# A change to a kernel

A Trainium2 kernel in raw Bass. Each change is traced through the code before it is run; then its result is given, and at the end why.

## The inputs

From the reference program:

~~~python
D_MODEL = 2048
BATCH = 1
SEQ = 256
DEPTH = 1
CHUNK = 64
HEAD_DIM = 64
D_MIX = D_MODEL
A_WIDTH = D_MIX // 4
B_WIDTH = D_MIX // 4
C_WIDTH = D_MIX // 4
D_WIDTH = D_MIX - A_WIDTH - B_WIDTH - C_WIDTH
A_HEADS = A_WIDTH // HEAD_DIM
B_HEADS = B_WIDTH // HEAD_DIM
C_HEADS = C_WIDTH // (2 * HEAD_DIM)
A_DECAY_LORA = 64
A_ICLR_LORA = 64
A_GATE_LORA = 128
B_LEFT_CHUNKS = 8
B_BAND = (B_LEFT_CHUNKS + 1) * CHUNK
REL_CLIP = 128
T5_BUCKETS = 32
T5_MAX_DIST = 128
Q_BLOCK = 128
CONV_WIDTH = 3
N_GROUPS = 4
EXPERTS_PER_GROUP = 8
N_EXPERTS = N_GROUPS * EXPERTS_PER_GROUP
TOP_K_IN_GROUP = 2
EXPERT_HIDDEN = 256
RMS_EPS = 1e-6
RWKV_GN_EPS = 64e-5
SUBLN_EPS = 1e-5
NEG_INF = -1e30
A_COLS = 3 * A_WIDTH + A_DECAY_LORA + A_ICLR_LORA + A_GATE_LORA
B_COLS = 3 * B_WIDTH
C_COLS = 3 * C_WIDTH
D_COLS = 3 * D_WIDTH
IN_COLS = A_COLS + B_COLS + C_COLS + D_COLS
kernel_name = "hybrid_parallel_heads_streaming_encoder"
~~~

The reference program's inputs, by name, type and shape:

~~~text
x: float32 [1, 256, 2048]
w_in: float32 [1, 2048, 6400]
w_out: float32 [1, 2048, 2048]
norm_mix: float32 [1, 2048]
norm_ffn: float32 [1, 2048]
norm_final: float32 [2048]
rwkv_mu: float32 [1, 1792]
rwkv_w0: float32 [1, 512]
rwkv_w2: float32 [1, 64, 512]
rwkv_a0: float32 [1, 512]
rwkv_a2: float32 [1, 64, 512]
rwkv_g2: float32 [1, 128, 512]
rwkv_k_k: float32 [1, 512]
rwkv_k_a: float32 [1, 512]
rwkv_r_k: float32 [1, 8, 64]
rwkv_gn_w: float32 [1, 512]
rwkv_gn_b: float32 [1, 512]
band_rel_bias: float32 [1, 8, 257]
t5_rel_bias: float32 [32, 4]
diff_lambda_q1: float32 [1, 64]
diff_lambda_k1: float32 [1, 64]
diff_lambda_q2: float32 [1, 64]
diff_lambda_k2: float32 [1, 64]
diff_subln_w: float32 [1, 128]
conv_w: float32 [1, 3, 512]
router_group_w: float32 [1, 2048, 4]
router_group_b: float32 [1, 4]
router_expert_w: float32 [1, 2048, 32]
router_expert_b: float32 [1, 32]
expert_w_gate: float32 [1, 32, 2048, 256]
expert_w_up: float32 [1, 32, 2048, 256]
expert_w_down: float32 [1, 32, 256, 2048]
~~~

## The kernel

This version passes the check below. Parts that the changes do not touch are left out, as marked.

~~~python
from contextlib import ExitStack
import math
import numpy as np
import concourse.bass as bass
from concourse import mybir
P = 128
SEQ, DM = 256, 2048
NM = SEQ // P
KT = DM // P
CH = 64
HD = 64
AW = DM // 4
AT = AW // P
A_COLS = 3 * AW + 64 + 64 + 128
IN_COLS = A_COLS + 9 * AW
U = 256
UA, UX = A_COLS // U, 3 * AW // U
NU_IN = IN_COLS // U
NU_OUT = DM // U
NGR, NEX, EH = 4, 8, 256
NS = 4
NW = 6
CAP = 64
NPAIR = NEX // 2
ROUNDS = SEQ // CAP
REL = 128
T5B = 32
SPAN = SEQ + P
NEG = -1e30
LAM_INIT = 0.8 - 0.6 * math.exp(-0.3 * 0)
DECAY_C = math.exp(-0.5)
def t5_onehot():
    starts = [(-255, 15), (-90, 14), (-63, 13), (-45, 12), (-31, 11), (-22, 10), (-15, 9), (-11, 8),
              (-7, 7), (-6, 6), (-5, 5), (-4, 4), (-3, 3), (-2, 2), (-1, 1), (0, 0), (1, 17), (2, 18),
              (3, 19), (4, 20), (5, 21), (6, 22), (7, 23), (8, 24), (12, 25), (16, 26), (23, 27),
              (32, 28), (46, 29), (64, 30), (91, 31)]
    t = np.zeros((T5B, SPAN), np.float32)
    for n, (r, b) in enumerate(starts):
        end = starts[n + 1][0] if n + 1 < len(starts) else SPAN - 255
        t[b, r + 255:min(end, SPAN - 255) + 255] = 1.0
    return t
def constants():
# ... lines 43 to 54 left out
    before = i < j
    slot = np.broadcast_to(np.arange(P), (P, P))
    down = np.broadcast_to(np.arange(NEX, 0, -1), (P, NEX))
    parts = [ident, ident[::-1], gram.reshape(P, -1), levels[:, 0], levels_t.reshape(P, -1), headones,
             before, slot, down]
    return np.concatenate([np.asarray(a, np.float32) for a in parts], 1)
def build(nc, A, out):
    f32, i32 = mybir.dt.float32, mybir.dt.int32
    ALU, ACT, AX = mybir.AluOpType, mybir.ActivationFunctionType, mybir.AxisListType.X
    ctx = ExitStack()
    with ctx:
        def sb(name, shape, dt=f32):
            return ctx.enter_context(nc.sbuf_tensor(name, shape, dt))
        def sem(name):
            return ctx.enter_context(nc.semaphore(name))
        ring = sb("ring", [P, NS, KT * U])
        KB = 256
        arena = sb("arena", [P, 123 * KB + 64])
        arena_base = nc.sbuf_base - (123 * KB + 64) * 4
        def at_r(name, kb, *shape):
            return nc.alloc_sbuf_tensor_at(name, [P] + list(shape), mybir.dt.float32r,
                                           offset=arena_base + int(kb * 1024))
        def at(kb, *shape):
            n = int(np.prod(shape))
            v = arena[:, int(kb * KB):int(kb * KB) + n]
            names = " ".join(f"d{i}" for i in range(len(shape)))
            if len(shape) == 1:
                return v
            return v.rearrange(f"p ({names}) -> p {names}", **{f"d{i}": s for i, s in enumerate(shape) if i})
# ... lines 84 to 95 left out
        AR = at(73, AT, 2, SEQ)
        nat = at(81, 3, NM, AW)
        NK = at(32, 16, 2, 2, P)
        X, XT = at(64, 16, P), at(93, 16, P)
        CT = at(101, 4, P)
        T1 = at(103, 2, 4, P)
        Gs, Us = at(103, 8, HD), at(105, 8, HD)
        S = [at(101, AT, 2 * HD), at(70, AT, 2 * HD)]
# ... lines 104 to 110 left out
        EX = at(78, 2, 2, 3 * P)
        PT = at(84, 2, 3, P)
# ... lines 113 to 128 left out
        NCONST = 14 * P + NEX
        const = sb("const", [P, NCONST])
        o = 0
        def cut(n):
            nonlocal o
            o += n
            return const[:, o - n:o]
# ... lines 136 to 140 left out
        headones, before, slot_ix = cut(P), cut(P), cut(P)
# ... lines 142 to 179 left out
        bank = [ctx.enter_context(nc.psum_tensor(f"bank{i}", [P, 512], f32)) for i in range(8)]
        K, PJ = bank[:6], bank[6:]
        rel_dram = nc.dram_tensor("rel_scratch", [8, 512], f32)
        t5_dram = nc.dram_tensor("t5_scratch", [4, SPAN], f32)
# ... lines 184 to 190 left out
        names = """logit_dif exp_done goh_done h_half oB_ev oC_ev lam_exp masked owo_used ohi_done olo_done
# ... lines 192 to 196 left out
            rt_ps rank_ps route_done dconv low_used high_used sel_done ga_ps
            ga_ev coef_ps coef_ev th_done h_done hT_ps hT_ev yg_act yg_dve selT_ps selT_ev sct_ps sct_ev go""".split()
        s = {n: sem(n) for n in names}
        class Steps:
            def __init__(self, eng, own):
                self.eng, self.own, self.count = eng, own, {}
            def __call__(self, ins, signal=None):
                g = signal if signal is not None else self.own
                self.count[g] = self.count.get(g, 0) + 1
                ins.then_inc(g, 1)
                self.eng.wait_ge(g, self.count[g])
# ... lines 208 to 212 left out
        NFRONT = NU_IN + NU_OUT
        NU_GROUP = 3 * NEX
        assert NU_GROUP % NW == 0
        NUQ = 12
        NSP = len(osplit)
        NAUX = 8
        def unit_bytes(k):
            return 32 if k % NUQ < 8 else 16
        def landed(k):
            return sum(unit_bytes(n) for n in range(k % NW, k + 1, NW))
        LAND = [landed(NU_GROUP - NW + i) for i in range(NW)]
        def slot(n):
            return n % NS
        def unit_ap(n):
            return ring[:, slot(n), :]
# ... lines 228 to 234 left out
        def bc(v, n=P):
            return bass.AP(v.tensor, v.offset, [[0, n]] + [list(a) for a in v.ap])
        def cols(v):
            return v.rearrange("l (t p) -> p (l t)", p=P)
        NCH, ITEMS = 4, 12
        def maps(i):
            return 2 if i < NCH else 1
        def mx_count(i):
            return 3 * sum(maps(n) for n in range(i + 1))
        @block.sync
        def _(sp):
            for m in range(NM):
                sp.dma_start(xs[:, m, :], x_v[m]).then_inc(x_ld[m], 16)
            for n in range(NFRONT):
                if n >= NS:
                    if n - NS < NU_IN:
                        sp.wait_ge(s["units_used"], n - NS + 1)
                    else:
                        sp.wait_ge(s["olo_done"], 2 * (n - NS + 1 - NU_IN))
                dst = unit_ap(n).rearrange("p (t c) -> p t c", t=KT)
                if n < NU_IN:
                    src = w_in_v[:, :, order[n] * U:(order[n] + 1) * U]
                else:
                    src = w_out_v[:, :, (n - NU_IN) * U:(n - NU_IN + 1) * U]
                sp.dma_start(dst, src).then_inc(ring_ld[slot(n)], 16)
# ... lines 260 to 263 left out
            def group(i, g):
                for k in range(NU_GROUP):
# ... lines 266 to 275 left out
                    if u < 8:
# ... lines 277 to 279 left out
                        sp.dma_start(d[:, 1], wu_v[g][h][u // 4][:, :, cols_]).then_inc(ld, 16)
                    else:
                        sp.dma_start(dst.rearrange("p (a n) -> p a n", a=2),
                                     wd_v[g][h][(u - 8) // 2][u % 2]).then_inc(ld, 16)
# ... lines 284 to 295 left out
        NPAR = 18
        @block.gpsimd
        def _(pool):
# ... lines 299 to 310 left out
            def rsqrt(t):
                pool.wait_ge(s["var_ready"], step.count.get(s["rstd_done"], 0) + 1)
                half = mhalf[:, 0:1]
                if len(t.shape) == 3:
                    half = half.unsqueeze(2)
                step(nc.gpsimd.tensor_tensor(t, t, half.to_broadcast(list(t.shape)), ALU.pow), s["rstd_done"])
# ... lines 317 to 353 left out
            for l in range(1, 6):
                for q in range(4):
                    n = (l - 1) * 4 + q
                    if n == 0:
                        pool.wait_ge(s["gram_ev"], 16)
                    else:
                        pool.wait_ge(s["t1_ps"], n)
                    src = NK[:, 4 * q:4 * q + 4, 0, 0, :]
# ... lines 362 to 386 left out
        def _(act):
            step = Steps(act, act_)
            A_ = nc.scalar.activation
            def copy(dst, src, signal=None, **kw):
                step(A_(dst, src, ACT.Copy, **kw), signal)
# ... lines 392 to 396 left out
            def evac(n, dst, **kw):
                act.wait_ge(s["units_used"], n + 1)
                copy(dst, PJ[n % 2][:, :].rearrange("p (a b) -> p a b", a=2), s["pj_evac"], **kw)
# ... lines 400 to 436 left out
            for i in range(20):
# ... lines 438 to 441 left out
                if i % 4 == 3:
                    u = i // 4
                    evac(nB + u, B_dst[u], scale=HD ** -0.5 if u < 2 else 1.0)
            evac(nB + 5, B_dst[5])
            for c in range(4):
                pb = CH * (c % 2)
                act.wait_ge(s["g_ps"], c + 1)
                copy(Gs[pb:pb + CH], K[0][pb:pb + CH, :].rearrange("p (h v) -> p h v", h=8), s["gs_ev"])
                evac(nC + c, C_dst[c], scale=HD ** -0.5 if c < 2 else 1.0)
            for i in (4, 5):
                evac(nC + i, C_dst[i])
            for m in range(NM):
                act.wait_ge(s["yt_ps"], m + 1)
                copy(yT[:, 0:4, m * P:(m + 1) * P], K[4 + m][:, :].rearrange("p (c n) -> p c n", c=4), s["yt_ev"])
            def exps(i):
                for j in range(maps(i)):
                    for m in range(NM):
                        act.wait_ge(s["mx_done"], mx_count(i))
                        lo, hi = P * m, P * m + P * (m + 1)
                        if i >= 2:
                            act.wait_ge(s["pt_ps"], i - 1)
                        step(A_(EX[:, i % 2, j, lo:hi], K[2 * (i % 2) + j][:, lo:hi], ACT.Exp,
                                bias=nmx[:, i % 2, j, m:m + 1], accum_out=rsum[:, i % 2, j, m:m + 1]), s["ex_done"])
            def pt_copy(i):
                act.wait_ge(s["pt_ps"], i + 1)
                if i >= 2:
                    act.wait_ge(s["o_ps"], i - 1)
                copy(PT[:, i % 2], K[4][:, 0:3 * P].rearrange("p (a b) -> p a b", a=3), s["pt_ev"])
            def out_squares(i):
                act.wait_ge(s["o_ps"], i + 1)
                if i >= 1:
                    act.wait_ge(s["yc_done"], i)
                for m in range(NM):
                    step(A_(th_junk[:, 0:P], PJ[i % 2][:, m * P:(m + 1) * P], ACT.Square,
                            accum_out=cst[:, m, 0:1]), s["osq_done"])
            def out_copy(i):
                act.wait_ge(s["oT_ps"], i + 1)
                copy(yT[:, 8 + i, :], K[5][:, 0:SEQ], s["oC_ev"])
            th_junk = at(72, P)
            exps(0)
            for i in range(ITEMS):
                if i + 1 < ITEMS:
                    exps(i + 1)
                pt_copy(i)
                if 0 <= i - 1 < NCH:
                    out_squares(i - 1)
                if 0 <= i - 2 < NCH:
                    out_copy(i - 2)
            act.wait_ge(s["oB_ev"], 8)
            for t in range(0, 4 * AT, 4):
                step(A_(yTr[:, 0, t:t + 4, :], yT[:, t:t + 4, :], ACT.Copy), s["yhi_done"])
            for i in range(2 * NU_OUT):
                n = NU_IN + i // 2
                act.wait_ge(ring_ld[slot(n)], 16 * (n // NS + 1))
                if i >= NSP:
                    act.wait_ge(s["owo_used"], i - NSP + 1)
                step(A_(osplit[i % NSP][:, 0, :], unit_ap(n)[:, (i % 2) * (KT * U // 2):(i % 2 + 1) * (KT * U // 2)],
                        ACT.Copy), s["ohi_done"])
            for b in range(8):
                act.wait_ge(s["xt2_ps"], b + 1)
                copy(xT[:, 2 * b:2 * b + 2, :], bank[b][:, :].rearrange("p (t n) -> p t n", t=2), s["xt2_ev"])
            act.wait_ge(s["logit_dif"], 1)
            step(A_(e_dif[:, :, 0:NGR], e_dif[:, :, 0:NGR], ACT.Exp), s["exp_done"])
            act.wait_ge(s["logit_dif"], 2)
            step(A_(e_dif[:, :, NGR:], e_dif[:, :, NGR:], ACT.Exp), s["exp_done"])
            act.wait_ge(s["route_done"], 1)
            def selT_copy(q, par):
                act.wait_ge(s["selT_ps"], q + 1)
                A_(SelT[:, par], bank[1][:, 0:2 * P].rearrange("p (m n) -> p m n", m=2),
                   ACT.Copy).then_inc(s["selT_ev"], 1)
            def xg_copy(q, par, b, bk):
                act.wait_ge(s["ga_ps"], q * 4 + (b + 1))
                A_(xg[:, par, 4 * b:4 * b + 4, :], bk[:, :].rearrange("p (t n) -> p t n", t=4),
                   ACT.Copy).then_inc(s["ga_ev"], 1)
            def group(i):
                for h in range(2):
                    q = i * 2 + h
                    def tanh(st_):
                        for n in ("low_used", "high_used"):
                            act.wait_ge(s[n], i * NU_GROUP + (NW + NUQ * h + 4 * st_ + 4))
                        A_(th[:, st_, :], bank[2 + st_][:, 0:EH], ACT.Tanh, scale=0.5).then_inc(s["th_done"], 1)
                    def hT_copy(st_):
                        act.wait_ge(s["hT_ps"], q * 2 + (st_ + 1))
                        A_(hT[:, st_], bank[0][:, 0:2 * P].rearrange("p (a b) -> p a b", a=2),
                           ACT.Copy).then_inc(s["hT_ev"], 1)
                    tanh(0)
                    hT_copy(0)
                    selT_copy(q + 1, (h + 1) % 2)
                    tanh(1)
                    xg_copy(q + 1, (h + 1) % 2, 0, bank[1])
                    xg_copy(q + 1, (h + 1) % 2, 1, bank[0])
                    xg_copy(q + 1, (h + 1) % 2, 2, bank[1])
                    hT_copy(1)
                    xg_copy(q + 1, (h + 1) % 2, 3, bank[1])
                    for n in ("low_used", "high_used"):
                        act.wait_ge(s[n], i * NU_GROUP + (NW + NUQ * (h + 1)))
                    for n in range(2):
                        A_(yg[:, n * 512:(n + 1) * 512], bank[4 + n][:, :], ACT.Copy).then_inc(s["yg_act"], 1)
            act.sem_inc(s["hT_ev"], 1)
            selT_copy(0, 0)
            for b in range(4):
                xg_copy(0, 0, b, bank[(b + 1) % 2])
            with act.Fori(0, NGR) as j:
                group(j)
            more = act.value_load(ovi[0:1, 0:1], min_val=0, max_val=1)
            with act.If(more):
                with act.Fori(1, ROUNDS) as r:
                    with act.Fori(0, NGR) as j:
                        group(r * NGR + j)
        @block.tensor
        def _(pe):
            MM = nc.tensor.matmul
            def T(dst, src):
                return nc.tensor.transpose(dst, src, ident)
            pe.wait_ge(const_ld, 16)
            for b in range(8):
                for m in range(NM):
                    if b == 0:
                        pe.wait_ge(s["xs_done"], m + 1)
                    for t in (2 * b, 2 * b + 1):
                        ins = T(bank[b][:, (t % 2) * SEQ + m * P:(t % 2) * SEQ + (m + 1) * P], xs[:, m, t::KT])
                ins.then_inc(s["xt_ready"], 1)
            pe.wait_ge(s["xt_done"], 8)
            def project(n, natural=False):
                pe.wait_ge(ring_ld[slot(n)], 16 * (n // NS + 1))
                if n >= 2:
                    pe.wait_ge(s["pj_evac"], n - 1)
                w = unit_ap(n).rearrange("p (t c) -> p t c", t=KT)
                for h in range(2):
                    for t in range(KT):
                        a, b = (xT[:, t, h * P:(h + 1) * P], w[:, t, :]) if natural else \
                            (w[:, t, h * P:(h + 1) * P], xT[:, t, :])
                        ins = MM(PJ[n % 2][:, h * U:(h + 1) * U], a, b, start=t == 0, stop=t == KT - 1)
                ins.then_inc(s["units_used"], 1)
            for n in range(UA + 2):
                project(n)
                if n == 2:
                    pe.wait_ge(par_ld, 16 * NPAR)
                    MM(K[0][0:4, 0:SPAN], t5t[:, :], t5h, start=True, stop=True).then_inc(s["t5_ps"], 1)
            pe.wait_ge(s["t5_ev"], 1)
            pe.wait_ge(s["tanhA"], 2)
            for c in range(AT):
                MM(K[c // 2][:, (c % 2) * SEQ:(c % 2 + 1) * SEQ], lora[0:64, c * P:(c + 1) * P], mA[0:64, 12, :],
                   start=True, stop=True)
                MM(K[2 + c // 2][:, (c % 2) * SEQ:(c % 2 + 1) * SEQ], lora[64:128, c * P:(c + 1) * P],
                   mA[64:128, 12, :], start=True, stop=True)
            pe.wait_ge(s["sgA"], 1)
            for m in range(NM):
                ins = MM(K[4 + m][:, :], mA[:, 13, m * P:(m + 1) * P], g2[:, :], start=True, stop=True)
            ins.then_inc(s["lora_ps"], 1)
            project(UA + 2)
            pe.wait_ge(s["kr_done"], 1)
            pe.wait_ge(s["lora_ev"], 8)
            for c in range(AT):
                ins = MM(K[c // 2][:, (c % 2) * SEQ:(c % 2 + 1) * SEQ], headones, kmod[:, c, :], start=True, stop=True)
            ins.then_inc(s["kkn_ps"], 1)
            for n in range(UA + 3, UA + 6):
                project(n)
            pe.wait_ge(s["prep_done"], 1)
            pe.wait_ge(s["g_ev"], 2)
            for m in range(NM):
                for c in range(AT):
                    ins = MM(K[5][:, m * 8 + 2 * c:m * 8 + 2 * c + 2], mA[:, 4 + c, m * P:(m + 1) * P],
                             headones[:, 0::HD], start=True, stop=True)
            ins.then_inc(s["bon_ps"], 1)
            pe.wait_ge(s["bon_ev"], 1)
            for i, src in enumerate((bh, kh, mA[:, 8:12, :])):
                for m in range(NM):
                    for c in range(AT):
                        ins = T(K[2 * i + m][:, c * P:(c + 1) * P], src[:, c, m * P:(m + 1) * P])
                    ins.then_inc(s["nat_ps"], 1)
            for pr in range(16):
# ... lines 614 to 616 left out
                if pr < 4:
                    pe.wait_ge(s["nat_ev"], pr + 1)
                else:
                    pe.wait_ge(s["gram_ev"], pr - 3)
                MM(K[pr % 4][:, 0:2 * P], bh[rows, c, tok], AR[rows, c, :, tok], start=True, stop=True)
# ... lines 622 to 633 left out
            def t1(i):
                q = i % 4
                pe.wait_ge(s["ct_done"], i + 1)
                pe.wait_ge(s["n_ev"], 4)
                if i >= 4:
                    pe.wait_ge(s["xu_ev"], 2 * (i - 3))
                if i >= 2:
                    pe.wait_ge(s["t1_ev"], i - 1)
                for k in range(4):
                    ins = MM(K[i % 2][:, k * P:(k + 1) * P], CT[:, k, :], X[:, 4 * q + k, :], start=True, stop=True)
                ins.then_inc(s["t1_ps"], 1)
            def xu(i):
                q = i % 4
                pe.wait_ge(s["t1_ev"], i + 1)
                if i >= 1:
                    pe.wait_ge(s["xu_ev"], 2 * i)
                for k in range(4):
                    MM(K[2][:, k * P:(k + 1) * P], XT[:, 4 * q + k, :], T1[:, i % 2, k, :], start=True, stop=True)
                for k in range(4):
                    ins = MM(K[3][:, k * P:(k + 1) * P], T1[:, i % 2, k, :], XT[:, 4 * q + k, :], start=True, stop=True)
                ins.then_inc(s["xu_ps"], 1)
# ... lines 655 to 668 left out
                def keys_of(h):
                    return slice(HD * (h % 2), HD * (h % 2) + HD)
# ... lines 671 to 712 left out
            def operands(i, j):
                if i >= NCH:
                    h = i - NCH
                    rows, c = slice(HD * (h % 2), HD * (h % 2) + HD), h // 2
                    return qB[rows, c, :], kB[rows, c, :], biasB[:, h, :]
                rows = slice(HD * j, HD * j + HD)
                return qC[rows, i, :], kC[rows, i, :], biasC[:, i, :]
            def scores(i):
                for j in range(maps(i)):
                    q_, k_, bias_ = operands(i, j)
                    b_ = K[2 * (i % 2) + j]
                    if i >= 2:
                        pe.wait_ge(s["ex_done"], mx_count(i - 2) // 3 * 2)
                    MM(b_[:, 0:P], flip, bias_[:, 0:P], start=True, stop=False)
                    MM(b_[:, 0:P], q_[:, 0:P], k_[:, 0:P], start=False, stop=True)
                    MM(b_[:, P:3 * P], flip, bias_[:, P:3 * P], start=True, stop=False)
                    ins = MM(b_[:, P:3 * P], q_[:, P:2 * P], k_, start=False, stop=True)
                ins.then_inc(s["sc_ps"], 1)
            def transpose_probs(i):
                pe.wait_ge(s["pn_done"], i + 1)
                if i >= 1:
                    pe.wait_ge(s["pt_ev"], i)
                for k in range(3):
                    ins = T(K[4][:, k * P:(k + 1) * P], EX[:, i % 2, 0, k * P:(k + 1) * P])
                ins.then_inc(s["pt_ps"], 1)
            def values(i):
# ... lines 739 to 744 left out
                if i < NCH:
# ... lines 746 to 748 left out
                    MM(bk[:, P:2 * P], pt[:, 2, :], v_[:, 1, :], start=False, stop=True).then_inc(s["o_ps"], 1)
                else:
                    h = i - NCH
                    o_, v_ = bk[HD * (h % 2):HD * (h % 2) + HD, :], vB[:, :, h * HD:(h + 1) * HD]
# ... lines 753 to 755 left out
            def transpose_out(i):
                pe.wait_ge(s["yc_done"], i + 1)
                if i >= 1:
                    pe.wait_ge(s["oC_ev"], i)
                for m in range(NM):
                    ins = T(K[5][:, m * P:(m + 1) * P], yc[:, m, :])
                ins.then_inc(s["oT_ps"], 1)
# ... lines 763 to 789 left out
                            MM(o_, yTr[:, 0, tt, tok], w[:, 0, t, :], start=tt == 0, stop=False)
                            MM(o_, yTr[:, 0, tt, tok], w[:, 1, t, :], start=False, stop=False)
                            ins = MM(o_, yTr[:, 1, tt, tok], w[:, 0, t, :], start=False, stop=tt == KT - 1)
                    ins.then_inc(s["owo_used"], 1)
            pe.wait_ge(s["wo_ev"], NU_OUT)
            for b in range(8):
                for m in range(NM):
                    if b == 0:
                        pe.wait_ge(s["xn2_done"], m + 1)
                    for t in (2 * b, 2 * b + 1):
                        ins = T(bank[b][:, (t % 2) * SEQ + m * P:(t % 2) * SEQ + (m + 1) * P], xn2[:, m, t::KT])
                ins.then_inc(s["xt2_ps"], 1)
            pe.wait_ge(s["xt2_ev"], 8)
            pe.wait_ge(par2_ld, 16 * 4)
            for m in range(NM):
                for t in range(KT):
                    ins = MM(bank[0][:, m * 36:(m + 1) * 36], xT[:, t, m * P:(m + 1) * P], rw[:, t, :],
                             start=t == 0, stop=t == KT - 1)
            ins.then_inc(s["rt_ps"], 1)
            pe.wait_ge(s["goh_done"], 1)
            R = bank[1]
            MM(R[:, 0:NP16], before, pm[:, 0, :], start=True, stop=True)
            MM(R[:, NP16:2 * NP16], ones[:, :], pm[:, 0, :], start=True, stop=False)
            MM(R[:, NP16:2 * NP16], before, pm[:, 1, :], start=False, stop=True)
            MM(R[:, 2 * NP16:3 * NP16], ones[:, :], pm[:, 0, :], start=True, stop=False)
            MM(R[:, 2 * NP16:3 * NP16], ones[:, :], pm[:, 1, :], start=False, stop=True).then_inc(s["rank_ps"], 1)
            def sel_transpose(q):
                pe.wait_ge(s["sel_done"], q + 1)
                for m in range(NM):
                    ins = T(bank[1][:, m * P:(m + 1) * P], Sel[:, m, :])
                ins.then_inc(s["selT_ps"], 1)
            def coefs(hq):
                for a in range(2):
                    for m in range(NM):
                        ins = MM(bank[0][CAP * a:CAP * a + CAP, 0:2], Sel[:, m, CAP * a:CAP * a + CAP],
                                 cw8[:, m, 4 * hq + 2 * a:4 * hq + 2 * a + 2], start=m == 0, stop=m == NM - 1)
                    ins.then_inc(s["coef_ps"], 1)
            def gather(b, bk):
                for k in range(4):
                    t = 4 * b + k
                    for m in range(NM):
                        ins = MM(bk[:, k * P:(k + 1) * P], xn2[:, m, t::KT], Sel[:, m, :], start=m == 0,
                                 stop=m == NM - 1)
                ins.then_inc(s["ga_ps"], 1)
            def scatter(par, n, m, bk):
                MM(bk[:, :], SelT[:, par, m, :], yg[:, n * 512:(n + 1) * 512], start=True,
                   stop=True).then_inc(s["sct_ps"], 1)
            def group(i):
                for h in range(2):
                    q = i * 2 + h
                    nxt, prv = (h + 1) % 2, (h + 1) % 2
                    def gate_up(st_, c):
                        k = NUQ * h + 4 * st_ + c
                        pe.wait_ge(moe_ld[k % NW], i * LAND[k % NW] + landed(k))
                        w = wslot[k % NW].rearrange("p (k a t n) -> p k a t n", k=2, a=2, t=4)
                        for t in range(4):
                            for a, used in enumerate(("low_used", "high_used")):
                                ins = MM(bank[2 + st_][CAP * a:CAP * a + CAP, :], xg[:, h, 4 * c + t, CAP * a:CAP * a + CAP],
                                         w[:, :, a, t, :], start=c == 0 and t == 0, stop=c == 3 and t == 3)
                                if t == 3:
                                    ins.then_inc(s[used], 1)
                    def hidden(st_):
                        pe.wait_ge(s["h_done"], q * 2 + (st_ + 1))
                        for k in range(2):
                            ins = T(bank[0][:, k * P:(k + 1) * P], hb[:, st_, k * P:(k + 1) * P])
                        ins.then_inc(s["hT_ps"], 1)
                    def down(st_, k):
                        kk = NUQ * h + 8 + 2 * st_ + k
                        pe.wait_ge(moe_ld[kk % NW], i * LAND[kk % NW] + landed(kk))
                        w = wslot[kk % NW].rearrange("p (a n) -> p a n", a=2)
                        for n in range(4):
                            for a, used in enumerate(("low_used", "high_used")):
                                ins = MM(bank[4 + n][CAP * a:CAP * a + CAP, :], hT[:, st_, k, CAP * a:CAP * a + CAP],
                                         w[:, a, n * 512:(n + 1) * 512], start=st_ == 0 and k == 0,
                                         stop=st_ == 1 and k == 1)
                                if n == 3:
                                    ins.then_inc(s[used], 1)
                    gate_up(0, 0)
                    gate_up(0, 1)
                    pe.wait_ge(s["yg_act"], q * 2 + 1)
                    pe.wait_ge(s["selT_ev"], q + 1)
                    pe.wait_ge(s["hT_ev"], q * 2 + 1)
                    pe.wait_ge(s["ga_ev"], q * 4 + 4)
                    scatter(prv, 0, 0, bank[0])
                    scatter(prv, 0, 1, bank[1])
                    gate_up(0, 2)
                    pe.wait_ge(s["yg_act"], q * 2 + 2)
                    pe.wait_ge(s["sct_ev"], q * 8 + 1)
                    scatter(prv, 1, 0, bank[0])
                    pe.wait_ge(s["sct_ev"], q * 8 + 2)
                    scatter(prv, 1, 1, bank[1])
                    gate_up(0, 3)
                    pe.wait_ge(s["yg_dve"], q * 2 + 1)
                    pe.wait_ge(s["sct_ev"], q * 8 + 3)
                    scatter(prv, 2, 0, bank[0])
                    pe.wait_ge(s["sct_ev"], q * 8 + 4)
                    scatter(prv, 2, 1, bank[1])
                    gate_up(1, 0)
                    pe.wait_ge(s["sct_ev"], q * 8 + 5)
                    hidden(0)
                    gate_up(1, 1)
                    pe.wait_ge(s["yg_dve"], q * 2 + 2)
                    pe.wait_ge(s["sct_ev"], q * 8 + 6)
                    scatter(prv, 3, 0, bank[1])
                    pe.wait_ge(s["hT_ev"], q * 2 + 2)
                    scatter(prv, 3, 1, bank[0])
                    gate_up(1, 2)
                    pe.wait_ge(s["sct_ev"], q * 8 + 7)
                    sel_transpose(q + 1)
                    pe.wait_ge(s["sct_ev"], q * 8 + 8)
                    coefs(nxt)
                    gate_up(1, 3)
                    pe.wait_ge(s["selT_ev"], q + 3)
                    gather(0, bank[1])
                    down(0, 0)
                    pe.wait_ge(s["coef_ev"], q + 2)
                    gather(1, bank[0])
                    pe.wait_ge(s["ga_ev"], q * 4 + 5)
                    gather(2, bank[1])
                    down(0, 1)
                    pe.wait_ge(s["ga_ev"], q * 4 + 6)
                    hidden(1)
                    pe.wait_ge(s["ga_ev"], q * 4 + 7)
                    gather(3, bank[1])
                    pe.wait_ge(s["hT_ev"], q * 2 + 3)
                    down(1, 0)
                    down(1, 1)
            pe.sem_inc(s["low_used"], NW)
            pe.sem_inc(s["high_used"], NW)
            sel_transpose(0)
            coefs(0)
            pe.wait_ge(s["selT_ev"], 2)
            gather(0, bank[1])
            pe.wait_ge(s["coef_ev"], 1)
            gather(1, bank[0])
            for b in (2, 3):
                pe.wait_ge(s["ga_ev"], b - 1)
                gather(b, bank[(b + 1) % 2])
            with pe.Fori(0, NGR) as j:
                group(j)
            more = pe.value_load(ovi[0:1, 0:1], min_val=0, max_val=1)
            with pe.If(more):
                with pe.Fori(1, ROUNDS) as r:
                    with pe.Fori(0, NGR) as j:
                        group(r * NGR + j)
            q = more * (2 * NGR * (ROUNDS - 1)) + 2 * NGR
            pe.wait_ge(s["yg_act"], q * 2 + 2)
            pe.wait_ge(s["yg_dve"], q * 2 + 2)
            for i in range(8):
                if i >= 2:
                    pe.wait_ge(s["sct_ev"], q * 8 + (i - 1))
                scatter(1, i // 2, i % 2, bank[i % 2])
        @block.vector
        def _(v):
            step = Steps(v, dve)
            V = nc.vector
            TT, TS, STT = V.tensor_tensor, V.tensor_scalar, V.scalar_tensor_tensor
            def norm(src, dst, gain, junk, m, signal=None):
                step(V.tensor_tensor_reduce(junk, src, src, 1.0, 0.0, ALU.mult, ALU.add, st[:, m:m + 1]))
                step(TS(st[:, m:m + 1], st[:, m:m + 1], 1.0 / DM, 1e-6, ALU.mult, ALU.add), s["var_ready"])
                v.wait_ge(s["rstd_done"], step.count[s["var_ready"]])
                step(STT(dst, src, st[:, m:m + 1], gain, ALU.mult, ALU.mult), signal)
            for m in range(NM):
                v.wait_ge(x_ld[m], 16)
                if m == 0:
                    v.wait_ge(gain_ld, 16)
                norm(xs[:, m, :], xs[:, m, :], gain1, junk1, m, s["xs_done"])
            v.wait_ge(par_ld, 16 * NPAR)
            step(TS(omu[:, :], mu[:, :], -1.0, 1.0, ALU.mult, ALU.add), s["prep"])
            step(TS(w0h[:, :], w0h[:, :], 0.5, None, ALU.mult), s["prep"])
            step(TS(a0h[:, :], a0h[:, :], 0.5, None, ALU.mult), s["prep"])
            step(TS(ok_a[:, :], k_a[:, :], -1.0, 1.0, ALU.mult, ALU.add), s["prep"])
            for i in range(2):
                step(V.tensor_tensor_reduce(lamv[:, 2 * i, :], lamv[:, 2 * i, :], lamv[:, 2 * i + 1, :], 1.0, 0.0,
                                            ALU.mult, ALU.add, lam[:, i:i + 1]), s["prep"])
            step(TS(subw[:, :], subw[:, :], 1.0 - LAM_INIT, None, ALU.mult), s["prep"])
            step(V.tensor_copy(relx[:, 0:P], relt[:, 2 * REL:2 * REL + 1].to_broadcast([8, P])), s["relx_done"])
            step(V.tensor_copy(relx[:, P - 1:P - 1 + 2 * REL + 1], relt[:, ::-1]), s["relx_done"])
            step(V.tensor_copy(relx[:, 3 * P:4 * P], relt[:, 0:1].to_broadcast([8, P])), s["relx_done"])
            v.wait_ge(s["pool_pad"], 2)
            for i in range(14):
                v.wait_ge(s["pj_evac"], i // 2 + 1)
                step(TS(mA[:, i, :], pA[:, i, 1:W1], omu[:, i:i + 1], None, ALU.mult))
                step(STT(mA[:, i, :], pA[:, i, 0:SEQ], mu[:, i:i + 1], mA[:, i, :], ALU.mult, ALU.add), s["mixA"])
            r_, k_, v_ = mA[:, 0:4, :], mA[:, 4:8, :], mA[:, 8:12, :]
            v.wait_ge(s["tanhA"], 2)
            step(TS(mA[:, 13, :], mA[:, 13, :], 0.5, 0.5, ALU.mult, ALU.add), s["sgA"])
            for c in range(AT):
                step(TS(kk[:, c, :], k_[:, c, :], k_k[:, c:c + 1], None, ALU.mult))
            step(TT(kmod, kk, kk, ALU.mult), s["kr_done"])
            v.wait_ge(s["lora_ev"], 8)
            step(TS(decay, decay, -0.5 * DECAY_C, -0.5 * DECAY_C, ALU.mult, ALU.add), s["decay_done"])
            step(TS(iclr, iclr, 0.5, 0.5, ALU.mult, ALU.add))
            v.wait_ge(s["knorm_done"], 2)
            step(TS(kmod, kmod, 1e-12, None, ALU.max))
            step(V.reciprocal(kmod, kmod))
            step(TT(kk, kk, kmod, ALU.mult))
            for c in range(AT):
                step(TS(kmod[:, c, :], iclr[:, c, :], k_a[:, c:c + 1], ok_a[:, c:c + 1], ALU.mult, ALU.add))
            step(TT(kmod, kmod, k_, ALU.mult))
            for c in range(AT):
                step(STT(k_[:, c, :], r_[:, c, :], r_k[:, c:c + 1], kmod[:, c, :], ALU.mult, ALU.mult))
# ... lines 992 to 1035 left out
            for c in range(4):
# ... lines 1037 to 1039 left out
                if c < 3:
                    v.wait_ge(s["s_ps"], c + 1)
                    for e in range(2):
# ... lines 1043 to 1045 left out
                        if c == 0:
                            step(V.tensor_copy(new, ps))
                        else:
                            step(TT(new, ps, old, ALU.add))
                        step(TT(new, new, pend[part, :, c:c + 1].to_broadcast([HD, AT, HD]), ALU.mult), s["s_ev"])
# ... lines 1051 to 1080 left out
            def scores(i):
                v.wait_ge(s["sc_ps"], i + 1)
                for j in range(maps(i)):
                    if i >= 2:
                        v.wait_ge(s["ex_done"], mx_count(i - 2) // 3 * 2)
                    for m in range(NM):
                        lo, hi = P * m, P * m + P * (m + 1)
                        step(V.tensor_reduce(mx[:, i % 2, j, m:m + 1], K[2 * (i % 2) + j][:, lo:hi], AX, ALU.max),
                             s["mx_done"])
                    step(TS(nmx[:, i % 2, j, :], mx[:, i % 2, j, :], -1.0, None, ALU.mult), s["mx_done"])
            def normalise(i):
# ... lines 1092 to 1096 left out
                for m in range(NM):
                    lo, hi = P * m, P * m + P * (m + 1)
                    E0, E1 = EX[:, b, 0, lo:hi], EX[:, b, 1, lo:hi]
                    step(TS(E0, E0, rinv[:, b, 0, m:m + 1], None, ALU.mult),
                         s["pn_done"] if n == 1 and m == 1 else None)
                    if n == 2:
                        step(STT(E0, E1, rinv[:, b, 1, m:m + 1], E0, ALU.mult, ALU.add),
                             s["pn_done"] if m == 1 else None)
            def output(i):
                if i >= NCH:
# ... lines 1107 to 1116 left out
                for m in range(NM):
                    step(STT(yc[:, m, :], PJ[i % 2][:, m * P:(m + 1) * P], cst[:, m, 1:2], subw[:, :], ALU.mult,
                             ALU.mult), s["yc_done"] if m == 1 else None)
            scores(0)
            for i in range(ITEMS + 1):
# ... lines 1122 to 1132 left out
            def add_out(u):
                v.wait_ge(s["owo_used"], 2 * u + 2)
                for m in range(NM):
                    t = x2[:, m, u * U:(u + 1) * U]
                    step(TT(t, t, K[2 * (u % 2) + m][:, 0:U], ALU.add), s["wo_ev"] if m == 1 else None)
            for i in range(2 * NU_OUT):
                n = NU_IN + i // 2
# ... lines 1140 to 1153 left out
            def b4(t, n):
                return t.to_broadcast([P, NM, n])
            def r(i):
                return rt[:, :, i:i + 1]
            def first_max(dst, val, best, n):
                step(TT(eq[:, :, 0:n], val, b4(best, n), ALU.is_equal))
                step(TT(eq[:, :, 0:n], eq[:, :, 0:n], down8[:, NEX - n:NEX].unsqueeze(1).to_broadcast([P, NM, n]),
                        ALU.mult))
                step(V.tensor_reduce(r(15), eq[:, :, 0:n], AX, ALU.max))
                step(TT(dst, eq[:, :, 0:n], b4(r(15), n), ALU.is_equal))
            lgg = lg[:, :, 0:NGR]
            step(V.tensor_reduce(r(0), lgg, AX, ALU.max))
            step(TT(e_dif[:, :, 0:NGR], lgg, b4(r(0), NGR), ALU.subtract), s["logit_dif"])
            first_max(goh[:, :, :], lgg, r(0), NGR)
            e_all = lg[:, :, NGR:36].rearrange("p m (g e) -> p m g e", g=NGR)
            for m in range(NM):
                step(TT(e32[:, m], e_all[:, m], goh[:, m, :].unsqueeze(2).to_broadcast([P, NGR, NEX]), ALU.mult))
                step(V.tensor_reduce(esel[:, m, :], e32[:, m].rearrange("p g e -> p e g"), AX, ALU.add))
            step(V.tensor_reduce(r(1), esel[:, :, :], AX, ALU.max))
            step(TT(e_dif[:, :, NGR:], esel[:, :, :], b4(r(1), NEX), ALU.subtract), s["logit_dif"])
            v.wait_ge(s["exp_done"], 2)
            step(V.tensor_reduce(r(2), e_dif[:, :, 0:NGR], AX, ALU.add))
            step(V.reciprocal(r(3), r(2)))
            epv = e_dif[:, :, NGR:]
            step(V.tensor_reduce(r(4), epv, AX, ALU.max))
            first_max(oh[:, :, :], epv, r(4), NEX)
            step(STT(ep[:, :, :], oh[:, :, :], -2.0, epv, ALU.mult, ALU.add))
            step(V.tensor_reduce(r(5), ep[:, :, :], AX, ALU.max))
            step(TT(r(6), r(4), r(5), ALU.add))
            step(V.reciprocal(r(7), r(6)))
            step(TT(r(7), r(7), r(3), ALU.mult))
            step(TT(r(8), r(4), r(7), ALU.mult))
            step(TT(r(9), r(5), r(7), ALU.mult))
            step(TT(cw8[:, :, :], oh[:, :, :], b4(r(8), NEX), ALU.mult))
            first_max(oh2[:, :, :], ep[:, :, :], r(5), NEX)
            step(TT(oh[:, :, :], oh[:, :, :], oh2[:, :, :], ALU.add))
            step(V.tensor_reduce(in_pair[:, :, :], oh[:, :, :].rearrange("p m (q e) -> p m q e", e=2), AX, ALU.max))
            for m in range(NM):
                step(TT(pm[:, m, :].rearrange("p (g q) -> p g q", g=NGR),
                        goh[:, m, :].unsqueeze(2).to_broadcast([P, NGR, NPAIR]),
                        in_pair[:, m, :].unsqueeze(1).to_broadcast([P, NGR, NPAIR]), ALU.mult),
                     s["goh_done"] if m == NM - 1 else None)
            step(TT(oh2[:, :, :], oh2[:, :, :], b4(r(9), NEX), ALU.mult))
            step(TT(cw8[:, :, :], cw8[:, :, :], oh2[:, :, :], ALU.add))
            for n in range(4):
                step(V.memset(yg[:, n * 512:(n + 1) * 512], 0.0), s["yg_act"] if n < 2 else s["yg_dve"])
            step(V.memset(SelT[:, 1], 0.0), s["selT_ev"])
            step(V.memset(keys[:, :, ROUNDS * NP16:], -1.0))
            v.wait_ge(s["rank_ps"], 1)
            step(TS(gk[:, :, :], bank[1][:, 0:2 * NP16].rearrange("p (m g) -> p m g", m=2), 1.0, None, ALU.add))
            step(TT(gk[:, :, :], gk[:, :, :], pm[:, :, :], ALU.mult))
            for n in range(ROUNDS):
                step(TS(keys[:, :, n * NP16:(n + 1) * NP16], gk[:, :, :], -1.0 - CAP * n, None, ALU.add))
            step(TS(ovf[:, 0:NP16], bank[1][:, 2 * NP16:3 * NP16], float(CAP), None, ALU.is_gt))
            step(V.tensor_reduce(ovf[:, NP16:NP16 + 1], ovf[:, 0:NP16], AX, ALU.max))
            step(V.tensor_copy(ovi[:, :], ovf[:, NP16:NP16 + 1]), s["route_done"])
            def select(col):
                TT(Sel[:, :, :].rearrange("p m (a c) -> p m a c", a=2),
                   slot_ix[:, 0:CAP].unsqueeze(1).unsqueeze(1).to_broadcast([P, NM, 2, CAP]),
                   keys[:, :, bass.ds(col, 2)].unsqueeze(3).to_broadcast([P, NM, 2, CAP]),
                   ALU.is_equal).then_inc(s["sel_done"], 1)
            def coef_copy(q, par):
                v.wait_ge(s["coef_ps"], q * 2 + 2)
                TS(coef[:, par, :], bank[0][:, 0:2], 0.5, None, ALU.mult).then_inc(s["coef_ev"], 1)
            def add_scattered(q, n, m, bk):
                v.wait_ge(s["sct_ps"], q * 8 + (2 * n + m + 1))
                t = x2[:, m, n * 512:(n + 1) * 512]
                TT(t, t, bk[:, :], ALU.add).then_inc(s["sct_ev"], 1)
            def group(i):
                for h in range(2):
                    q = i * 2 + h
                    def gating(st_):
                        v.wait_ge(s["th_done"], q * 2 + (st_ + 1))
                        b = bank[2 + st_]
                        STT(hb[:, st_, :], th[:, st_, :], 1.0, b[:, 0:EH], ALU.add, ALU.mult).then_inc(s["h_half"], 1)
                        v.wait_ge(s["h_half"], q * 2 + (st_ + 1))
                        STT(hb[:, st_, :], hb[:, st_, :], coef[:, h, st_:st_ + 1], b[:, EH:2 * EH], ALU.mult,
                            ALU.mult).then_inc(s["h_done"], 1)
                    v.wait_ge(s["ga_ps"], q * 4 + 4)
                    select(q * 2 + 2)
                    add_scattered(q, 0, 0, bank[0])
                    add_scattered(q, 0, 1, bank[1])
                    add_scattered(q, 1, 0, bank[0])
                    add_scattered(q, 1, 1, bank[1])
                    v.wait_ge(s["coef_ev"], q + 1)
                    gating(0)
                    add_scattered(q, 2, 0, bank[0])
                    add_scattered(q, 2, 1, bank[1])
                    add_scattered(q, 3, 0, bank[1])
                    add_scattered(q, 3, 1, bank[0])
                    coef_copy(q + 1, (h + 1) % 2)
                    gating(1)
                    for n in ("low_used", "high_used"):
                        v.wait_ge(s[n], i * NU_GROUP + (NW + NUQ * (h + 1)))
                    for n in range(2, 4):
                        V.tensor_copy(yg[:, n * 512:(n + 1) * 512], bank[4 + n][:, :]).then_inc(s["yg_dve"], 1)
            select(0)
            coef_copy(0, 0)
            with v.Fori(0, NGR) as j:
                group(j)
            more = v.value_load(ovi[0:1, 0:1], min_val=0, max_val=1)
            with v.If(more):
                with v.Fori(1, ROUNDS) as r_:
                    with v.Fori(0, NGR) as j:
                        group(r_ * NGR + j)
            q = more * (2 * NGR * (ROUNDS - 1)) + 2 * NGR
            for i in range(8):
                add_scattered(q, i // 2, i % 2, bank[i % 2])
            v.wait_ge(s["sct_ev"], q * 8 + 8)
            v.wait_ge(gain3_ld, 16)
            for m in range(NM):
                norm(x2[:, m, :], xn2[:, m, :], gain3, junk2, m, s["go"])
INPUTS = ["x", "w_in", "w_out", "norm_mix", "norm_ffn", "norm_final", "rwkv_mu", "rwkv_w0", "rwkv_w2", "rwkv_a0",
         "rwkv_a2", "rwkv_g2", "rwkv_k_k", "rwkv_k_a", "rwkv_r_k", "rwkv_gn_w", "rwkv_gn_b", "band_rel_bias",
         "t5_rel_bias", "diff_lambda_q1", "diff_lambda_k1", "diff_lambda_q2", "diff_lambda_k2", "diff_subln_w",
         "conv_w", "router_group_w", "router_group_b", "router_expert_w", "router_expert_b", "expert_w_gate",
         "expert_w_up", "expert_w_down"]
def kernel(**inputs):
    import concourse.bacc as bacc
    from concourse.bass_utils import run_bass_kernel_spmd
    nc = bacc.Bacc("TRN2", target_bir_lowering=False, num_devices=1)
    arrays, A = {}, {}
    given = {n: np.ascontiguousarray(inputs[n]) for n in INPUTS}
    given["const"] = constants()
    given["t5_onehot"] = t5_onehot()
    for name, a in given.items():
        arrays[f"in_{name}"] = a
        A[name] = nc.dram_tensor(f"in_{name}", a.shape, mybir.dt.from_np(a.dtype), kind="ExternalInput").ap()
    out = nc.dram_tensor("out", (1, SEQ, DM), mybir.dt.float32, kind="ExternalOutput").ap()
    build(nc, A, out)
    r = run_bass_kernel_spmd(nc, [arrays], core_ids=[0])
    return r.results[0]["out"]
~~~

## The check

Each version is built for the chip and then run in the instruction-level simulator with its race detector on. The run must end, and the outputs must be finite and agree with the reference within bounds. A version can fail by a data race, a semaphore race, a deadlock, NaN or inf, wrong values, a read of memory that it has not written, or a refusal by the build. The simulator fills memory that was never written with NaN and refuses most reads of bytes that still belong to an earlier tile.

## Change 1, to the kernel above

~~~diff
--- before.py
+++ after.py
@@ -526,13 +526,13 @@
                            ACT.Copy).then_inc(s["hT_ev"], 1)
                     tanh(0)
                     hT_copy(0)
+                    tanh(1)
                     selT_copy(q + 1, (h + 1) % 2)
-                    tanh(1)
                     xg_copy(q + 1, (h + 1) % 2, 0, bank[1])
                     xg_copy(q + 1, (h + 1) % 2, 1, bank[0])
                     xg_copy(q + 1, (h + 1) % 2, 2, bank[1])
+                    xg_copy(q + 1, (h + 1) % 2, 3, bank[1])
                     hT_copy(1)
-                    xg_copy(q + 1, (h + 1) % 2, 3, bank[1])
                     for n in ("low_used", "high_used"):
                         act.wait_ge(s[n], i * NU_GROUP + (NW + NUQ * (h + 1)))
                     for n in range(2):
@@ -864,53 +864,37 @@
                                          stop=st_ == 1 and k == 1)
                                 if n == 3:
                                     ins.then_inc(s[used], 1)
-                    gate_up(0, 0)
-                    gate_up(0, 1)
-                    pe.wait_ge(s["yg_act"], q * 2 + 1)
+                    for c in range(4):
+                        if c == 2:
+                            pe.wait_ge(s["ga_ev"], q * 4 + 4)
+                        gate_up(0, c)
                     pe.wait_ge(s["selT_ev"], q + 1)
                     pe.wait_ge(s["hT_ev"], q * 2 + 1)
-                    pe.wait_ge(s["ga_ev"], q * 4 + 4)
-                    scatter(prv, 0, 0, bank[0])
-                    scatter(prv, 0, 1, bank[1])
-                    gate_up(0, 2)
-                    pe.wait_ge(s["yg_act"], q * 2 + 2)
-                    pe.wait_ge(s["sct_ev"], q * 8 + 1)
-                    scatter(prv, 1, 0, bank[0])
-                    pe.wait_ge(s["sct_ev"], q * 8 + 2)
-                    scatter(prv, 1, 1, bank[1])
-                    gate_up(0, 3)
-                    pe.wait_ge(s["yg_dve"], q * 2 + 1)
-                    pe.wait_ge(s["sct_ev"], q * 8 + 3)
-                    scatter(prv, 2, 0, bank[0])
-                    pe.wait_ge(s["sct_ev"], q * 8 + 4)
-                    scatter(prv, 2, 1, bank[1])
+                    for n in range(4):
+                        pe.wait_ge(s["yg_act" if n < 2 else "yg_dve"], q * 2 + (n % 2 + 1))
+                        for m in range(NM):
+                            if n:
+                                pe.wait_ge(s["sct_ev"], q * 8 + (2 * n + m - 1))
+                            scatter(prv, n, m, bank[m])
                     gate_up(1, 0)
-                    pe.wait_ge(s["sct_ev"], q * 8 + 5)
+                    pe.wait_ge(s["sct_ev"], q * 8 + 8)
                     hidden(0)
-                    gate_up(1, 1)
-                    pe.wait_ge(s["yg_dve"], q * 2 + 2)
-                    pe.wait_ge(s["sct_ev"], q * 8 + 6)
-                    scatter(prv, 3, 0, bank[1])
+                    for c in range(1, 4):
+                        gate_up(1, c)
+                    sel_transpose(q + 1)
                     pe.wait_ge(s["hT_ev"], q * 2 + 2)
-                    scatter(prv, 3, 1, bank[0])
-                    gate_up(1, 2)
-                    pe.wait_ge(s["sct_ev"], q * 8 + 7)
-                    sel_transpose(q + 1)
-                    pe.wait_ge(s["sct_ev"], q * 8 + 8)
                     coefs(nxt)
-                    gate_up(1, 3)
                     pe.wait_ge(s["selT_ev"], q + 3)
                     gather(0, bank[1])
-                    down(0, 0)
                     pe.wait_ge(s["coef_ev"], q + 2)
                     gather(1, bank[0])
                     pe.wait_ge(s["ga_ev"], q * 4 + 5)
                     gather(2, bank[1])
-                    down(0, 1)
-                    pe.wait_ge(s["ga_ev"], q * 4 + 6)
-                    hidden(1)
                     pe.wait_ge(s["ga_ev"], q * 4 + 7)
                     gather(3, bank[1])
+                    down(0, 0)
+                    down(0, 1)
+                    hidden(1)
                     pe.wait_ge(s["hT_ev"], q * 2 + 3)
                     down(1, 0)
                     down(1, 1)
@@ -1235,12 +1219,12 @@
                     add_scattered(q, 0, 1, bank[1])
                     add_scattered(q, 1, 0, bank[0])
                     add_scattered(q, 1, 1, bank[1])
+                    add_scattered(q, 2, 0, bank[0])
+                    add_scattered(q, 2, 1, bank[1])
+                    add_scattered(q, 3, 0, bank[0])
+                    add_scattered(q, 3, 1, bank[1])
                     v.wait_ge(s["coef_ev"], q + 1)
                     gating(0)
-                    add_scattered(q, 2, 0, bank[0])
-                    add_scattered(q, 2, 1, bank[1])
-                    add_scattered(q, 3, 0, bank[1])
-                    add_scattered(q, 3, 1, bank[0])
                     coef_copy(q + 1, (h + 1) % 2)
                     gating(1)
                     for n in ("low_used", "high_used"):
~~~

### Trace

**Step 1. The hunks.**
- ACT `group`: `tanh(1)` (bank 3, `th_done`) moves ahead of `selT_copy` (bank 1). `xg_copy(..., 3, bank[1])` moves ahead of `hT_copy(1)` (bank 0).
- PE `group`: all four `gate_up(0, c)` come first, with the wait `ga_ev >= 4q+4` at c == 2. The eight scatters then run together, `bank[m]` for both halves, so n = 3 swaps its banks.
- PE, later half: `gate_up(1,0)`, wait `sct_ev >= 8q+8`, `hidden(0)`, `gate_up(1,1..3)`, `sel_transpose`, wait `hT_ev >= 2q+2`, `coefs`, four gathers, `down(0,*)`, `hidden(1)`, `down(1,*)`. The wait `ga_ev >= 4q+6` goes away.
- DVE `group`: eight `add_scattered` run before `gating(0)`, n = 3 using banks 0 and 1.

**Step 2. xg before gate_up(0, c).** Could c = 0 or 1 read an xg chunk not yet copied? For q = 0 the preamble loop waits `ga_ev >= 1` and `>= 2`, which covers chunks 0 and 1. For q = 3 the previous group waited `ga_ev >= 2*4+7 = 15`, chunks 0 to 2 of q = 3. The c == 2 wait gives 16, all four. Closed by these waits.

Bank 2 is free: the previous `hidden(0)` waited for `h_done`, which follows both the tanh read and the two gating reads. The same argument with `hidden(1)` frees bank 3.

**Step 3. Start of the scatters.** `hT_ev` is 1 after `act.sem_inc`. `hT_copy(0)` of q makes it 2q+2 and `hT_copy(1)` makes it 2q+3. The wait for 2q+1 means, from q = 1 on, that the previous `hT_copy(1)` has left bank 0; `ga_ev >= 4q+4` means that the xg copies have left banks 0 and 1. `selT_ev >= q+1` is met by the memset at q = 0 and by the copy of q-1 later, which is the parity `prv` reads.

The yg waits come out as `yg_act` 2q+1, 2q+2 and `yg_dve` 2q+1, 2q+2 for n = 0..3. These match the four memsets at q = 0 and one group's copies afterwards.

**Step 4. Scatter against add.** DVE adds in index order 2n+m, each raising `sct_ev`. The wait is `8q + 2n + m - 1`:
- n=1, m=0: 8q+1, the add of (0,0), bank 0.
- n=1, m=1: 8q+2, the add of (0,1), bank 1.
- n=2, m=0: 8q+3, the add of (1,0), bank 0.
- n=3, m=1: 8q+6, the add of (2,1), bank 1.

Each count is exactly the previous reader of the same bank. DVE reads (3,0) from bank 0 and (3,1) from bank 1, as PE now writes them. No swap is left unmatched. The epilogue uses `bank[i % 2]` on both engines and is unchanged.

**Step 5. Does moving gating(0) behind eight adds form a cycle?** PE needs `sct_ev >= 8q+8` and then `h_done >= 2q+1` for `hidden(0)`. The adds need only scatters, all issued before. `gating(0)` needs `th_done >= 2q+1`; ACT's `tanh(0)` needs `low_used` and `high_used` at 6+12q+4, reached by `gate_up(0,3)`, also issued before. Its coef is covered by `coef_ev >= q+1`. No cycle.

**Step 6. tanh(1) ahead of selT_copy.** ACT now blocks until `low_used` is 6+12q+8, raised by `gate_up(1,3)`. PE issues that before `sel_transpose` and before its wait `selT_ev >= q+3`. Between them PE waits only for `hidden(0)`'s `h_done`; the following `hT_ev >= 2q+2` comes from `hT_copy(0)`, which stands before `tanh(1)` on ACT. In the old PE order this ACT order would have blocked selT evacuation until `gate_up(1,3)`; in the new one the gate is already issued. Closed.

The unit order k = 0..11 consumed by PE is unchanged, so slots `k % NW` and the released counts stay the same. The sync `group` waits are partly left out and are not guessed at.

**Step 7. Banks 0 and 1 in the later half.** `hidden(0)` writes bank 0 after `sct_ev` 8q+8, the last add. `sel_transpose(q+1)` writes bank 1 after the same wait; its Sel comes from `sel_done >= q+2`, made by DVE at the group top. `coefs` writes bank 0 after `hT_ev >= 2q+2`. `gather(0)` writes bank 1 after `selT_ev >= q+3`, and `gather(1)` writes bank 0 after `coef_ev >= q+2`. DVE reaches `coef_copy` after `gating(0)`, which does not depend on the gathers.

`gather(2)` waits 4q+5, the copy of chunk 0 from bank 1. `gather(3)` waits 4q+7, the copy of chunk 2 from bank 1. That count also includes chunk 1 from bank 0, so it replaces the removed 4q+6 for `hidden(1)`. No engine is left reading a bank that PE writes; the Trainium skill's PSUM page treats such sharing as an error even at different addresses in one bank and quadrant.

**Step 8. ACT tail and hT.** ACT takes xg chunk 3, then `hT_copy(1)`. `gather(3)` precedes `hidden(1)` on PE, so the orders agree. `gating(1)` needs `th_done` 2q+2, already produced by the moved `tanh(1)`. `down(0,*)` reads `hT[:,0]` after `hT_ev >= 2q+2`; `down(1,*)` waits 2q+3. Banks 4 to 7 were released by the yg waits before the scatters. The group-end counts 6+12(q+1) are reached by `down(1,1)`.

**Step 9. Write-after-read on shared buffers.** `selT_copy(q+1)` overwrites the parity the scatters read, but waits for `selT_ps >= q+2`, raised after all scatters. The Trainium skill's TensorE page says that matmuls complete in program order, so this covers them. `select` overwrites Sel after `ga_ps >= 4q+4`, behind the earlier transpose, coefs and gathers. xg and hT are overwritten only after later PE signals. `yg` is rewritten after the final down counts, later than the scatters.

Could x2 adds of consecutive groups race on DVE? PE waits `sct_ev >= 8q+8` before the next group's scatters, and DVE waits for their `sct_ps`; this orders them through semaphores.

**Step 10. Last trip and epilogue.** At q = 7, `sel_transpose(8)`, coefs and gathers use the padding keys, as before. If overflow rounds run, q continues to 31 with the same algebra. The epilogue's bank 1 was last read by xg chunk 3. That copy now precedes `hT_copy(1)`, and ScalarE's queue is strict FIFO by the TensorE page; PE also waits `yg_act >= 2q+2`, a later ACT copy. SelT parity 1 holds q = 7 or 31, as `scatter(1, ...)` expects.

Is FIFO start enough here as completion? The chain does rely on ACT's order: nothing in the epilogue waits for that copy's own `ga_ev` count, but `yg_act >= 2q+2` is raised by the yg copies, which stand behind it in ACT's queue as they did before the change. The last sensitive point is thus no weaker than before the change.

**Step 11. Weighing.** No fault follows from the printed lines. The riskiest new access is `hidden(1)` writing bank 0 without the 4q+6 wait, closed by `pe.wait_ge(s["ga_ev"], q * 4 + 7)`. The riskiest wait order is the early `tanh(1)`, closed by `gate_up(1,3)` standing before `sel_transpose`. The forecast is a pass.

Verdict before the run: it passes the check (chance of passing: 92 in 100).

### Result

The version passed the check. It also gave the right result on a Trainium2 chip.

## Why change 1 passed

A near version failed with a data race:

~~~text
RaceCondition: Single-core race (core 0)
READ(arena) without proper synchronization with prior op WRITE(arena) which is Activation instruction #174, but this READ is only synchronized with Activation instructions through #173.
Prior Instruction I-1386 : ACT Activation wait:S[ga_ps]>=3 out=[dt.float32@arena_set+13312:[[31552, 128], [1, 512]]] in=[dt.float32@bank1_set:[[512, 128], [1, 512]], 0, 1, 0] func=ActivationFunctionType.Copy  update:S[ga_ev]++1
[cut]
~~~

From that version to this one:

~~~diff
--- before.py
+++ after.py
@@ -866,8 +866,9 @@
                                     ins.then_inc(s[used], 1)
                     for c in range(4):
+                        if c == 2:
+                            pe.wait_ge(s["ga_ev"], q * 4 + 4)
                         gate_up(0, c)
                     pe.wait_ge(s["selT_ev"], q + 1)
                     pe.wait_ge(s["hT_ev"], q * 2 + 1)
-                    pe.wait_ge(s["ga_ev"], q * 4 + 4)
                     for n in range(4):
                         pe.wait_ge(s["yg_act" if n < 2 else "yg_dve"], q * 2 + (n % 2 + 1))
~~~

The easiest break was gate_up reading `xg` before ACT had filled it. The matmuls of `gate_up(0, c)` read chunk c. In the kernel before the change, `ga_ev >= 4q+4` stood before `gate_up(0, 2)`; grouping the four calls could have lost that. This version keeps it inside the loop at `if c == 2:`. Chunks 0 and 1 are covered earlier: at q = 0 by the preamble waits `ga_ev` 1 and 2, later by the previous group's wait for `q * 4 + 7`.

The near version had the wait only after the loop. Its message names an ACT copy with `wait:S[ga_ps]>=3`, reading bank1, writing 512 elements of `arena` and raising `ga_ev`. That matches `xg_copy(0, 0, 2, ...)`. The READ was synchronized only one Activation instruction short of it, which fits PE's preamble wait of 2, the copy of chunk 1. The message does not name the reader; likely it is a matmul of `gate_up(0, 2)` at q = 0.

The rule comes from the code and the message: a PE read of `xg` needs a wait that covers the ACT copy that wrote that chunk, such as one for `ga_ev` at that copy's count or a later one. The other regrouped accesses hold by printed counts: the scatters of n = 0 stand behind `hT_ev >= 2q+1` and `ga_ev >= 4q+4`, those of n = 1 to 3 wait for `8q + 2n + m - 1`, and `ga_ev >= 4q+7` includes the bank 0 copy at 4q+6 before `hidden(1)`.

The trace in hindsight. The forecast was right. Step 2 decided it: it counted 1 and 2 for q = 0, 15 for q = 3, and 16 at c == 2. Step 6 is false in "Between them PE waits only for hidden(0)'s `h_done`": `hidden(0)` stands before `gate_up(1,1..3)`, and between `gate_up(1,3)` and the `selT_ev` wait PE waits for `sel_done >= q+2` and `hT_ev >= 2q+2`. Both are met without `selT_copy`, so the conclusion stands. Step 10 is false in "use the padding keys" for q = 7: `select(q * 2 + 2)` takes columns 16 and 17, which are keys of round 1, and the -1.0 padding from column `ROUNDS * NP16` = 64 is reached only at q = 31. The change does not touch this selection, so the verdict stands. Step 11 ranked `hidden(1)` riskiest; the near run shows the placement of the 4q+4 wait mattered at least as much. Step 6 left the sync queue's partly omitted waits open; the result settles that doubt, as well as the deadlock and bank doubts, for the simulator, and the chip gave right values.

To carry over. When interleaved matmuls are regrouped, check for each chunk read that a wait covering its copy still stands before that read, including on the first trip, where the preamble waits here cover only chunks 0 and 1.
